# A change to a kernel

A Trainium2 kernel in Tile. Each change is traced through the code before it is run; then its result is given, and at the end why.

## The inputs

From the reference program:

~~~python
D_MODEL = 1024
BATCH = 1
SEQ = 256
DEPTH = 1
N_MEM = 256
ATTN_HEADS = 8
HEAD_DIM = 64
D_ATTN = ATTN_HEADS * HEAD_DIM
D_CONV = D_MODEL - D_ATTN
CONV_WIDTH = 31
Q_BLOCK = 128
MEM_HEADS = 4
MEM_HEAD_DIM = D_MODEL // MEM_HEADS
N_GROUPS = 4
EXPERTS_PER_GROUP = 8
N_EXPERTS = N_GROUPS * EXPERTS_PER_GROUP
TOP_K_IN_GROUP = 2
D_EXPERT = D_MODEL // 2
EPS = 1e-6
OFF_Q = 0
OFF_K = OFF_Q + D_ATTN
OFF_V = OFF_K + D_ATTN
OFF_F = OFF_V + D_ATTN
OFF_C = OFF_F + ATTN_HEADS
D_IN = OFF_C + 2 * D_CONV
kernel_name = "hybrid_fox_conformer_hmoe_block"
_drawn_inputs = setup_inputs
def setup_inputs(seed: int = 0) -> dict:
    key = jax.random.key(seed)
    ks = iter(jax.random.split(key, 32))
    f32 = jnp.float32
    def nrm(shape, fan_in):
        return jax.random.normal(next(ks), shape, f32) * (fan_in ** -0.5)
    def gain(shape):
        return 1.0 + 0.02 * jax.random.normal(next(ks), shape, f32)
    def small(shape):
        return 0.01 * jax.random.normal(next(ks), shape, f32)
    L = DEPTH
    return {
        "x": jax.random.normal(next(ks), (BATCH, SEQ, D_MODEL), f32),
        "mem": jax.random.normal(next(ks), (BATCH, N_MEM, D_MODEL), f32),
        "norm_mix_g": gain((L, D_MODEL)),
        "w_in": nrm((L, D_MODEL, D_IN), D_MODEL),
        "b_forget": jax.random.uniform(next(ks), (L, ATTN_HEADS), f32, 1.0, 6.0),
        "b_glu": small((L, 2 * D_CONV)),
        "w_dw": nrm((L, CONV_WIDTH, D_CONV), CONV_WIDTH),
        "b_dw": small((L, D_CONV)),
        "conv_ln_g": gain((L, D_CONV)),
        "conv_ln_b": small((L, D_CONV)),
        "attn_out_g": gain((L, D_ATTN)),
        "w_out": nrm((L, D_ATTN + D_CONV, D_MODEL), D_ATTN + D_CONV),
        "norm_mem_g": gain((L, D_MODEL)),
        "mem_norm_g": gain((L, D_MODEL)),
        "w_mq": nrm((L, D_MODEL, D_MODEL), D_MODEL),
        "w_mkv": nrm((L, D_MODEL, 2 * D_MODEL), D_MODEL),
        "w_mo": nrm((L, D_MODEL, D_MODEL), D_MODEL),
        "norm_ffn_g": gain((L, D_MODEL)),
        "w_route_group": nrm((L, D_MODEL, N_GROUPS), D_MODEL),
        "b_route_group": small((L, N_GROUPS)),
        "w_route_expert": nrm((L, N_GROUPS, D_MODEL, EXPERTS_PER_GROUP), D_MODEL),
        "b_route_expert": small((L, N_GROUPS, EXPERTS_PER_GROUP)),
        "w_gate": nrm((L, N_EXPERTS, D_MODEL, D_EXPERT), D_MODEL),
        "w_up": nrm((L, N_EXPERTS, D_MODEL, D_EXPERT), D_MODEL),
        "w_down": nrm((L, N_EXPERTS, D_EXPERT, D_MODEL), D_EXPERT),
        "final_g": gain((D_MODEL,)),
    }
def setup_inputs(seed=0):
    import zlib
    import numpy as np
    out = dict(_drawn_inputs(seed))
    spreads = {}
    factors = {'b_glu': 3.1,
     'b_dw': 3.665,
     'conv_ln_b': 4.497,
     'norm_mem_g': 4.624,
     'mem_norm_g': 5.375,
     'b_route_group': 25.176,
     'b_route_expert': 55.86,
     'final_g': 7.86,
     'norm_ffn_g': 8.0}
    for name, (base, spread) in spreads.items():
        noise = np.random.default_rng([zlib.crc32(name.encode()), seed]).standard_normal(out[name].shape)
        drawn = base * np.exp(spread * noise) if base else spread * noise
        out[name] = __import__('jax').numpy.asarray(drawn.astype(out[name].dtype))
    for name, factor in factors.items():
        out[name] = (out[name] * factor).astype(out[name].dtype)
    return out
~~~

## The kernel

This version passes the check below. Parts that the changes do not touch are left out, as marked.

~~~python
import math
from collections import deque
from contextlib import ExitStack
import concourse.bass as bass
import concourse.tile as tile
from concourse import mybir
from concourse.bass import ds
from concourse.masks import make_identity
F32 = mybir.dt.float32
F32R = mybir.dt.float32r
BF16 = mybir.dt.bfloat16
I32 = mybir.dt.int32
U32 = mybir.dt.uint32
AF = mybir.ActivationFunctionType
OP = mybir.AluOpType
AX = mybir.AxisListType
PSUM = bass.MemoryType.PSUM
P = 128
D = 1024
S = 256
NT = S // P
NJ = D // P
HEADS = 8
DA = 512
DC = 512
CW = 31
MH = 4
NG = 4
EPG = 8
NE = 32
DE = 512
EPS = 1e-6
CAP = 32
NITEM = 2 * S // CAP
NEG = -1.0e30
OFF_K = DA
OFF_V = 2 * DA
OFF_C = 3 * DA + HEADS
VF = 260
SLOT = 8 * VF
NTAP = 12
NPIECE = 6
AHEAD = 80
AHEAD_ATT = 150
NSLOT0 = 9
NSLOT1 = 4
NSLOT2 = 5
NSLOT3 = 4
NWARM = 7
class Ring:
    def __init__(self, tc):
        self.tc = tc
        self.nc = tc.nc
        self.size = {}
        self.first = 0
        self.todo = deque()
        self.free = deque()
        self.live = []
    def grow(self, stack, name, n, floats=2048):
        pool = stack.enter_context(self.tc.tile_pool(name=name, bufs=n, reuse_waits="tile"))
        self.size[pool] = floats
        self.free.extend([pool] * n)
        self.pump(self.first)
    def spare(self):
        pool = self.free.popleft()
        return pool.tile([P, self.size[pool]], F32, tag="w", name="spare")
    def queue(self, key, shape, src):
        self.todo.append((key, shape, src))
    def pump(self, limit=1000):
        while self.todo and self.free and limit:
            limit -= 1
            key, shape, src = self.todo.popleft()
            pool = self.free.popleft()
            n = math.prod(shape)
            assert n <= self.size[pool]
            t = pool.tile([P, self.size[pool]], F32, tag="w", name="w")
            v = t[:, :n]
            if len(shape) == 2:
                v = v.rearrange("p (a b) -> p a b", a=shape[0])
            self.nc.sync.dma_start(v, src)
            self.live.append((key, v, pool))
    def take(self, key):
        for e in self.live:
            if e[0] == key:
                self.live.remove(e)
                return e[1], e[2]
        raise KeyError(key)
    def done(self, pool):
        self.free.append(pool)
        self.pump()
def down_cols(g):
    return [(0, 512), (512, 512)] if g < NE // 4 - 1 else [(0, 512), (512, 256), (768, 256)]
def body(tc, a, out):
    nc = tc.nc
    V, A, G, T = nc.vector, nc.scalar, nc.gpsimd, nc.tensor
# ... lines 96 to 106 left out
    const = top.enter_context(tc.tile_pool(name="const", bufs=1))
    pre_ps = ExitStack()
    ps = pre_ps.enter_context(tc.tile_pool(name="ps", bufs=1, space=PSUM))
    pre = ExitStack()
    prec = pre.enter_context(tc.tile_pool(name="prec", bufs=1, side="right"))
    keep = top.enter_context(tc.tile_pool(name="keep", bufs=1))
    def mm_ps(name, shape=(P, 512)):
        return ps.tile(list(shape), F32, tag="mm", name=name, bufs=4)
    def sc_ps(name, shape=(P, 512)):
        return ps.tile(list(shape), F32, tag="sc", name=name, bufs=2)
    def tr_ps(name, shape=(P, 512)):
        return ps.tile(list(shape), F32, tag="tr", name=name, bufs=2)
    A.preload_act_table_set("natural_log_exp_and_others")
    X = const.tile([P, NT, D], F32, name="X")
    xv = x.rearrange("(i p) d -> p i d", p=P)
    gvec = {}
    def gain(nm, lay, key):
        t = (const if key == "norm_ffn_g" else prec).tile([P, NJ], F32, name="g_" + key)
        nc.sync.dma_start(t, a[nm][0].rearrange(lay, k=NJ))
        gvec[key] = t
    nc.sync.dma_start(X[:, 0], xv[:, 0])
    nc.sync.dma_start(X[:, 1], xv[:, 1])
    gain("norm_mix_g", "(p k) -> p k", "norm_mix_g")
    ident = const.tile([P, P], F32, name="ident")
    make_identity(nc, ident)
    eps_t = const.tile([P, 1], F32, name="eps_t")
    V.memset(eps_t, EPS)
    ones = const.tile([P, P], F32, name="ones")
    V.memset(ones, 1.0)
    onesd = prec.tile([P, P], F32, name="onesd")
    V.memset(onesd, 1.0 / DC)
    U = const.tile([P, P], F32, name="U")
    G.affine_select(out=U, in_=ones, pattern=[[1, P]], compare_op=OP.is_ge, fill=0.0,
                    base=0, channel_multiplier=-1)
    Ub = const.tile([P, P], BF16, name="Ub")
    G.tensor_copy(Ub, U)
    onesb = const.tile([P, P], BF16, name="onesb")
    G.memset(onesb, 1.0)
    cmask = prec.tile([P, 2 * P], F32, name="cmask")
    G.memset(cmask, 0.0)
    G.affine_select(out=cmask[:, P:], in_=cmask[:, P:], pattern=[[-1, P]], compare_op=OP.is_ge,
                    fill=NEG, base=0, channel_multiplier=1)
    iota32 = const.tile([P, NE], F32, name="iota32")
    G.iota(iota32, pattern=[[1, NE]], base=0, channel_multiplier=0,
           allow_small_or_imprecise_dtypes=True)
    iota1 = const.tile([P, CAP], F32, name="iota1")
    G.iota(iota1, pattern=[[1, CAP]], base=1, channel_multiplier=0,
           allow_small_or_imprecise_dtypes=True)
    WR = const.tile([P, NJ, 8 + NE], F32, name="WR")
    G.memset(WR, 0.0)
    BR = const.tile([P, 8 + NE], F32, name="BR")
    G.memset(BR, -3.0e38)
    iotag = const.tile([P, NG, EPG], F32, name="iotag")
    G.iota(iotag, pattern=[[1, NG], [0, EPG]], base=0, channel_multiplier=0,
           allow_small_or_imprecise_dtypes=True)
    bfor = prec.tile([P, HEADS], F32, name="bfor")
    pT = prec.tile([P, P], F32, name="pT")
    qTm = prec.tile([P, 20], F32, name="qTm")
    ring = Ring(tc)
    winv = w_in.rearrange("(p j) n -> p j n", j=NJ)
    wmqv = w_mq.rearrange("(k p) n -> p k n", p=P)
    wmkvv = w_mkv.rearrange("(p j) n -> p j n", j=NJ)
    woutv = w_out.rearrange("(k p) n -> p k n", p=P)
    wmov = w_mo.rearrange("(k p) n -> p k n", p=P)
    small = top.enter_context(tc.tile_pool(name="small", bufs=2))
    rings = ExitStack()
    ring.grow(rings, "ring0", NSLOT0, SLOT)
    def qcols(key, view, c0, n):
        ring.queue(key, (NJ, n), view[:, :, c0:c0 + n])
# ... lines 176 to 195 left out
    for h in range(2):
        for c in range(2):
            ring.queue(("mo", c, h), (4, 512), wmov[:, 4 * h:4 * h + 4, 512 * c:512 * c + 512])
    for g in range(NE // 4):
        for kind, w in (("eg", w_gate), ("eu", w_up)):
            for h in range(2):
                for q in range(4):
                    wv = w[4 * g + q].rearrange("(p j) f -> p j f", j=NJ)
                    ring.queue((kind, g, h, q), (4, DE), wv[:, 4 * h:4 * h + 4, :])
        for n, (c0, w) in enumerate(down_cols(g)):
            for q in range(4):
                wv = w_down[4 * g + q].rearrange("(p j) n -> p j n", j=4)
                ring.queue(("ed", g, n, q), (4, w), wv[:, :, c0:c0 + w])
    ring.pump(2)
    with tc.tile_pool(name="prm", bufs=1, side="right") as prm:
        prow = prm.tile([P, P], F32, name="prow")
        qrow = prm.tile([20, P], F32, name="qrow")
        nc.sync.dma_start(prow[0:124, :], a["w_dw"][0].rearrange("t (c p) -> (t c) p", p=P))
        nc.sync.dma_start(prow[124:128, :], a["b_dw"][0].rearrange("(c p) -> c p", p=P))
        nc.sync.dma_start(qrow[0:8, :], a["b_glu"][0].rearrange("(c p) -> c p", p=P))
        nc.sync.dma_start(qrow[8:12, :], a["conv_ln_g"][0].rearrange("(c p) -> c p", p=P))
        nc.sync.dma_start(qrow[12:16, :], a["conv_ln_b"][0].rearrange("(c p) -> c p", p=P))
        nc.sync.dma_start(qrow[16:20, :], a["attn_out_g"][0].rearrange("(c p) -> c p", p=P))
        t = tr_ps("prm_t")
        T.transpose(t[:, 0:P], prow, ident)
        T.transpose(t[:, P:P + 20], qrow, ident[0:20, 0:20])
        V.tensor_copy(pT, t[:, 0:P])
        V.tensor_copy(qTm, t[:, P:P + 20])
    b_dw = pT[:, 124:128]
    b_glu = qTm[:, 0:8]
    ln_g = qTm[:, 8:12]
    ln_b = qTm[:, 12:16]
    ao_g = qTm[:, 16:20]
    gain("mem_norm_g", "(p k) -> p k", "mem_norm_g")
    ring.pump(4)
    nc.sync.dma_start(bfor, a["b_forget"][0].partition_broadcast(P))
    gain("norm_mem_g", "(k p) -> p k", "norm_mem_g")
    gain("norm_ffn_g", "(p k) -> p k", "norm_ffn_g")
    gain("norm_ffn_g", "(k p) -> p k", "norm_ffn_g_b")
    nc.sync.dma_start(WR[:, :, 0:NG], a["w_route_group"][0].rearrange("(k p) g -> p k g", p=P))
    for g in range(NG):
        nc.sync.dma_start(WR[:, :, 8 + EPG * g:8 + EPG * (g + 1)],
# ... lines 238 to 240 left out
    ring.first = 1000
    ring.pump()
    def rsqrt(src, scale, shape, name, pool=None):
        pool = pool or small
        r = pool.tile(shape, F32, tag=name + "r", name=name + "r")
        A.activation(r, src, AF.Ln, scale=scale, bias=eps_t)
        A.activation(r, r, AF.Exp, scale=-0.5)
        v = pool.tile(shape, F32, tag=name + "v", name=name + "v")
        V.tensor_scalar(v, src, scale, EPS, op0=OP.mult, op1=OP.add)
        t = pool.tile(shape, F32, tag=name + "t", name=name + "t")
        V.tensor_mul(t, r, r)
        V.tensor_mul(t, t, v)
        V.tensor_scalar(t, t, -0.5, 1.5, op0=OP.mult, op1=OP.add)
        V.tensor_mul(r, r, t)
        return r
    def ssq(ss, src, eng):
        n = src.shape[1]
        if eng is A:
            junk = prec.tile([P, D], BF16, tag="junkA", name="junkA")
            A.activation(junk[:, :n], src, AF.Square, accum_out=ss)
        else:
            junk = prec.tile([P, D], BF16, tag="junkV", name="junkV")
            V.scalar_tensor_tensor(junk[:, :n], src, 1.0, src, op0=OP.mult, op1=OP.mult, accum_out=ss)
    def ssq_rstd(src, n, name):
        ss = small.tile([P, NT], F32, tag=name + "ss", name=name + "ss")
        for i in range(NT):
            ssq(ss[:, i:i + 1], src[:, i], V if i == 1 else A)
        return rsqrt(ss, 1.0 / n, [P, NT], name)
    memp = pre.enter_context(tc.tile_pool(name="memp", bufs=1, side="right"))
    kmT = memp.tile([P, NJ, S], F32, name="kmT")
    wsp = pre.enter_context(tc.tile_pool(name="wsp", bufs=NPIECE, side="right", reuse_waits="tile"))
    actA = pre.enter_context(tc.tile_pool(name="actA", bufs=1, side="right"))
    mid = ExitStack()
    actB = mid.enter_context(tc.tile_pool(name="actB", bufs=1, side="right"))
    vmp = mid.enter_context(tc.tile_pool(name="vmp", bufs=1, side="right"))
    vm = vmp.tile([P, NT, D], F32, name="vm")
    nsplit = [0]
    def split(v):
        m = v.shape[2]
        n = 2 * VF // m
        for k in range(0, v.shape[1], n):
            src = v[:, k:k + n]
            with tc.high_priority(AHEAD):
                hi = wsp.tile([P, 2 * VF], F32R, tag="WH", name="WH")[:, :n * m].rearrange("p (a b) -> p a b", a=n)
                lo = wsp.tile([P, 2 * VF], F32R, tag="WL", name="WL")[:, :n * m].rearrange("p (a b) -> p a b", a=n)
# ... lines 286 to 290 left out
    def mm3(o, L, R, first, last):
        T.matmul(o, L[0], R[0], start=first, stop=False)
        T.matmul(o, L[0], R[1], start=False, stop=False)
        T.matmul(o, L[1], R[0], start=False, stop=last)
    def act_pair(pool, name):
        return (pool.tile([P, NJ, S], F32R, tag="aH", name=name + "H"),
                pool.tile([P, NJ, S], F32R, tag="aL", name=name + "L"))
    def put_split(pair, j, src, g):
        A.activation(pair[0][:, j], src, AF.Copy, scale=g)
        V.scalar_tensor_tensor(pair[1][:, j], src, g, pair[0][:, j].bitcast(F32), op0=OP.mult, op1=OP.subtract)
    def transposed(pair, src, g, k0, k1, cols, name):
        for k2 in range(k0, k1, 2):
            t = tr_ps(name + "t", (P, 2, S))
            for kk in range(2):
                for i in range(NT):
                    T.transpose(t[:, kk, i * P:(i + 1) * P], src[:, i, cols(k2 + kk)], ident)
            for kk in range(2):
                put_split(pair, k2 + kk, t[:, kk], g[:, k2 + kk:k2 + kk + 1])
    def strided(j):
        return slice(j, None, NJ)
    def blocked(k):
        return slice(k * P, (k + 1) * P)
    def normed(src, dst):
        for i in range(NT):
            ss = small.tile([P, 1], F32, tag="nrmss", name="nrmss")
            ssq(ss, src[:, i], V if i == 1 else A)
            r = rsqrt(ss, 1.0 / D, [P, 1], "nrm1")
            if i == 0:
                V.tensor_scalar(dst[:, i], src[:, i], r, None, op0=OP.mult)
            else:
                A.activation(dst[:, i], src[:, i], AF.Copy, scale=r)
    def wstat(key, pair, name):
        w, pool = ring.take(key)
        o = [mm_ps(name, (P, S)) for _ in range(2)]
        for j, W in enumerate(split(w)):
            for b in range(2):
                bs = slice(b * P, (b + 1) * P)
                mm3(o[b], (W[0][:, bs], W[1][:, bs]), (pair[0][:, j], pair[1][:, j]), j == 0, j == NJ - 1)
        ring.done(pool)
        return o
    def astat(key, pair, n, name, outs=None, first=True, last=True, j0=0):
        w, pool = ring.take(key)
        if outs is None:
            outs = [mm_ps(name) for _ in range(NT)]
        nj = w.shape[1]
        for jj, W in enumerate(split(w)):
            for i in range(NT):
                ts_ = slice(i * P, (i + 1) * P)
                mm3(outs[i][:, :n], (pair[0][:, j0 + jj, ts_], pair[1][:, j0 + jj, ts_]), W,
                    first and jj == 0, last and jj == nj - 1)
        ring.done(pool)
        return outs
    attn = ExitStack()
    atp = attn.enter_context(tc.tile_pool(name="atp", bufs=1, side="right"))
    cvp = attn.enter_context(tc.tile_pool(name="cvp", bufs=1, side="right"))
    sel = atp.tile([P, HEADS, P], F32, name="sel")
    G.memset(sel, 0.0)
    for o_ in (0, 64):
        G.affine_select(out=sel, in_=sel, pattern=[[-1, HEADS], [0, P]], compare_op=OP.not_equal, fill=1.0,
                        base=-o_, channel_multiplier=1)
    cpad = atp.tile([P, NT, P], F32, name="cpad")
    G.memset(cpad, 0.0)
    normed(X, vm)
    hT = act_pair(actA, "h")
    transposed(hT, vm, gvec["norm_mix_g"], 0, NJ, strided, "h")
    mraw, mpool = ring.take(("mem", 0))
    normed(mraw, mraw)
    mT = act_pair(actB, "m")
    z = cvp.tile([P, 4, S + CW - 1], F32, name="z")
    V.memset(z[:, :, 0:CW - 1], 0.0)
    y = cvp.tile([P, 4, S], F32, name="y")
    def conv_taps(cb):
        acc = sc_ps("cacc", (P, S))
        V.tensor_scalar(acc, z[:, cb, 0:S], pT[:, cb:cb + 1], b_dw[:, cb:cb + 1], op0=OP.mult, op1=OP.add)
        for t in range(1, CW):
            dst = acc if t < CW - 1 else y[:, cb]
            V.scalar_tensor_tensor(dst, z[:, cb, t:t + S], pT[:, 4 * t + cb:4 * t + cb + 1], acc,
                                   op0=OP.mult, op1=OP.add)
            yield
    def all_taps():
        for cb in range(4):
            yield from conv_taps(cb)
    taps = all_taps()
    def some_taps(n):
        for _ in range(n):
            next(taps, None)
    def conv_chunk(c):
        pa = wstat(("ca", c), hT, "pa")
        pg = wstat(("cg", c), hT, "pg")
        for b in range(2):
            cb = 2 * c + b
            sg = cvp.tile([P, S], F32, tag="sg", name="sg", bufs=2)
            A.activation(sg, pg[b], AF.Sigmoid, bias=b_glu[:, 4 + cb:5 + cb])
            V.scalar_tensor_tensor(z[:, cb, CW - 1:], pa[b], b_glu[:, cb:cb + 1], sg, op0=OP.add, op1=OP.mult)
# ... lines 385 to 389 left out
    qT = atp.tile([P, 4, S], F32, name="qT")
    kT = atp.tile([P, 4, S], F32, name="kT")
    vS = atp.tile([P, NT, DA], F32, name="vS")
    fS = atp.tile([P, NT, HEADS], F32, name="fS")
# ... lines 394 to 411 left out
    ab = atp.tile([P, NT, HEADS], F32, name="ab")
    V.tensor_scalar(ab, fS, -1.0, None, op0=OP.mult)
    V.tensor_tensor(ab, ab, fS, op=OP.min)
    A.activation(ab, ab, AF.Exp)
    A.activation(ab, ab, AF.Ln, bias=1.0)
    lf = atp.tile([P, NT, HEADS], F32, name="lf")
    V.scalar_tensor_tensor(lf, fS, 0.0, ab, op0=OP.min, op1=OP.subtract)
    cps = tr_ps("cps")
    T.matmul(cps[:, 0:8], U, lf[:, 0], start=True, stop=True)
    T.matmul(cps[:, 8:16], ones, lf[:, 0], start=True, stop=False)
    T.matmul(cps[:, 8:16], U, lf[:, 1], start=False, stop=True)
    cS = atp.tile([P, NT, HEADS], F32, name="cS")
    V.tensor_copy(cS.rearrange("p i h -> p (i h)"), cps[:, 0:16])
    for o_ in (0, 64):
        V.tensor_scalar(cpad[:, :, o_:o_ + HEADS], cS, -1.0, None, op0=OP.mult)
    nct = tr_ps("nct")
    for i in range(NT):
        T.transpose(nct[:, i * P:(i + 1) * P], cpad[:, i], ident)
    ncT = atp.tile([P, S], F32, name="ncT")
    V.tensor_copy(ncT, nct[:, 0:S])
    att = atp.tile([P, NT, DA], F32, name="att")
    att_sum = [small.tile([P, HEADS], F32, tag="rs%d" % i, name="rs", bufs=1) for i in range(NT)]
    def att_scores(i, hq):
        nk = (i + 1) * P
        sp = [sc_ps("sp", (P, 2, S)) for _ in range(2)]
        for k in range(2):
            hp = 2 * hq + k
            for hh in range(2):
                r = slice(64 * hh, 64 * hh + 64)
                T.matmul(sp[hh][:, k, :nk], qT[r, hp, i * P:(i + 1) * P], kT[r, hp, 0:nk], start=True, stop=False)
            for hh in range(2):
                r = slice(64 * hh, 64 * hh + 64)
                T.matmul(sp[hh][:, k, :nk], sel[r, 2 * hp + hh], ncT[r, 0:nk], start=False, stop=True)
        res = []
        for hh in range(2):
            sb = atp.tile([P, 2, S], F32, tag="sb", name="sb", bufs=4)
            for k in range(2):
                h = 2 * (2 * hq + k) + hh
                V.scalar_tensor_tensor(sb[:, k, :nk], sp[hh][:, k, :nk], cS[:, i, h:h + 1],
                                       cmask[:, 2 * P - nk:], op0=OP.add, op1=OP.add)
            nm = small.tile([P, 2], F32, tag="nm", name="nm")
            V.tensor_reduce(nm, sb[:, :, :nk], AX.X, OP.max, negate=True)
            for k in range(2):
                h = 2 * (2 * hq + k) + hh
                A.activation(sb[:, k, :nk], sb[:, k, :nk], AF.Exp, bias=nm[:, k:k + 1],
                             accum_out=att_sum[i][:, h:h + 1])
            res.append(sb)
        return res
    po = {}
    def att_values(i, hq, sbs):
# ... lines 462 to 464 left out
        for hh in range(2):
# ... lines 466 to 469 left out
            pt = atp.tile([P, 2, 2, P], F32, tag="pt", name="pt", bufs=2)
# ... lines 471 to 476 left out
        if hq == 1:
            rr = small.tile([P, HEADS], F32, tag="rr", name="rr")
# ... lines 479 to 498 left out
    V.tensor_tensor(y, y, mu.unsqueeze(1).to_broadcast([P, 4, S]), op=OP.subtract)
# ... lines 500 to 505 left out
    V.tensor_tensor(y, y, lr.unsqueeze(1).to_broadcast([P, 4, S]), op=OP.mult)
# ... lines 507 to 514 left out
    def mem_values(c):
        os_ = astat(("mv", c, 0), mT, 512, "pmv", last=False)
        astat(("mv", c, 1), mT, 512, "pmv", outs=os_, first=False, j0=4)
        for i in range(NT):
            A.copy(vm[:, i, 512 * c:512 * c + 512], os_[i])
# ... lines 520 to 533 left out
    cr = mid.enter_context(tc.tile_pool(name="cr", bufs=2, side="right", reuse_waits="tile"))
    rm = ssq_rstd(X, D, "nrm")
    rsc = small.tile([P, NT], F32, name="rsc")
    V.tensor_scalar(rsc, rm, 1.0 / math.sqrt(D // MH), None, op0=OP.mult)
    oT = act_pair(actA, "oT")
    def cross_scores(h):
        o = wstat(("mq", h), h2, "pmq")
        qm = cr.tile([P, 2, S], F32, tag="qm", name="qm")
        for b in range(2):
            A.copy(qm[:, b], o[b])
        sp = sc_ps("csp", (P, NT, S))
# ... lines 545 to 547 left out
        nm = small.tile([P, NT], F32, tag="cnm", name="cnm")
        V.tensor_reduce(nm, sp, AX.X, OP.max, negate=True)
        V.tensor_mul(nm, nm, rsc)
        pr = cr.tile([P, NT, S], F32, tag="pr", name="pr")
        rs = small.tile([P, NT], F32, tag="crs", name="crs")
# ... lines 553 to 559 left out
    def cross_values(h, pr):
# ... lines 561 to 564 left out
        pt = cr.tile([P, NT, S], F32, tag="cpt", name="cpt")
# ... lines 566 to 584 left out
    ss2 = small.tile([P, NT, 2], F32, name="ss2")
# ... lines 586 to 599 left out
    def rtile(n, name, dt=F32):
        return keep.tile([P, NT, n], dt, name=name)
    lp = [sc_ps("lp") for _ in range(NT)]
    for k in range(NJ):
        for i in range(NT):
            T.matmul(lp[i][:, 0:8 + NE], tT[:, k, i * P:(i + 1) * P], WR[:, k], start=k == 0, stop=k == NJ - 1)
    ss = small.tile([P, NT], F32, name="ss")
    V.tensor_add(ss, ss2[:, :, 0], ss2[:, :, 1])
    r2 = rsqrt(ss, 1.0 / D, [P, NT], "r2", keep)
    lg = rtile(8 + NE, "lg")
    for i in range(NT):
        V.scalar_tensor_tensor(lg[:, i], lp[i][:, 0:8 + NE], r2[:, i:i + 1], BR, op0=OP.mult, op1=OP.add)
    lgb = keep.tile([P, 8 + NE], BF16, name="lgb")
    A.copy(lgb, lg[:, 1])
    def keep_warm(n):
        t = sc_ps("warm", (8 + NE, 512))
        for _ in range(n):
            T.matmul(t, lgb, onesb.unsqueeze(1).to_broadcast([P, 4, P]), start=True, stop=True)
    key = keep.tile([P, NT, NE], F32, name="key")
    GT = keep.tile([P, NT, NE], F32, name="GT")
    gm, gi = rtile(8, "gm"), rtile(8, "gi", U32)
    for i in range(NT):
        V.max(gm[:, i], lg[:, i, 0:8])
        V.max_index(gi[:, i], gm[:, i], lg[:, i, 0:8])
    gidx = rtile(1, "gidx")
    V.tensor_copy(gidx, gi[:, :, 0:1])
    el = rtile(NE, "el")
    for i in range(NT):
        V.tensor_scalar(el[:, i], iotag.rearrange("p g e -> p (g e)"), gidx[:, i], NEG, op0=OP.not_equal, op1=OP.mult)
    V.tensor_add(el, el, lg[:, :, 8:])
    em, ei = rtile(8, "em"), rtile(8, "ei", U32)
    for i in range(NT):
        V.max(em[:, i], el[:, i])
        V.max_index(ei[:, i], em[:, i], el[:, i])
    ids = rtile(2, "ids")
    V.tensor_copy(ids, ei[:, :, 0:2])
    M = rtile(NE, "M", BF16)
    for i in range(NT):
        V.tensor_scalar(M[:, i], iota32, ids[:, i, 0:1], None, op0=OP.is_equal)
        V.scalar_tensor_tensor(M[:, i], iota32, ids[:, i, 1:2], M[:, i], op0=OP.is_equal, op1=OP.add)
    keep_warm(NWARM)
    pp = sc_ps("pp")
    T.matmul(pp[:, 0:NE], Ub, M[:, 0], start=True, stop=True)
    T.matmul(pp[:, NE:2 * NE], onesb, M[:, 0], start=True, stop=False)
    T.matmul(pp[:, NE:2 * NE], Ub, M[:, 1], start=False, stop=True)
    V.tensor_tensor(key.rearrange("p i e -> p (i e)"), pp[:, 0:2 * NE], M.rearrange("p i e -> p (i e)"), op=OP.mult)
    pre.close()
    pre_ps.close()
    mo = top.enter_context(tc.tile_pool(name="moe", bufs=1, side="right", reuse_waits="tile"))
    ring.grow(rings, "ring3", NSLOT3)
    ps2 = top.enter_context(tc.tile_pool(name="ps2", bufs=4, space=PSUM, reuse_waits="tile"))
    psY = top.enter_context(tc.tile_pool(name="psY", bufs=1, space=PSUM, reuse_waits="tile"))
    gff = gvec["norm_ffn_g"]
    def e_ps(name, shape=(P, 512)):
        return ps2.tile(list(shape), F32, tag="e", name=name)
    Yp = [[psY.tile([P, 512], F32, name="Y%d%d" % (i, n)) for n in range(2)] for i in range(NT)]
    def pick_mats(key_v, n, eng):
        w = n // CAP
        Sv = mo.tile([P, NT, n], F32, tag="S", name="S")
        SR = mo.tile([P, NT, n], F32, tag="SR", name="SR")
        V.tensor_tensor(Sv.rearrange("p i (q c) -> p (i q) c", c=CAP),
                        iota1.unsqueeze(1).to_broadcast([P, NT * w, CAP]),
                        key_v.unsqueeze(2).to_broadcast([P, NT * w, CAP]), op=OP.is_equal)
        A.activation(SR[:, 0], Sv[:, 0], AF.Copy, scale=r2[:, 0:1])
        eng.tensor_scalar(SR[:, 1], Sv[:, 1], r2[:, 1:2], None, op0=OP.mult)
        return Sv, SR
    def gate_mats(Sv, g_v, n):
        w = n // CAP
        GS = mo.tile([P, NT, n], F32, tag="GS", name="GS")
        V.tensor_tensor(GS.rearrange("p i (q c) -> p (i q) c", c=CAP),
                        Sv.rearrange("p i (q c) -> p (i q) c", c=CAP),
                        g_v.unsqueeze(2).to_broadcast([P, NT * w, CAP]), op=OP.mult)
        return GS
    def gather(SR, n):
        tg = mo.tile([P, NJ, n], F32, tag="tg", name="tg", bufs=2)
        for jb in range(2):
            t = e_ps("tgp", (P, 4, n))
            for j in range(4):
                for i in range(NT):
                    T.matmul(t[:, j], X[:, i, 4 * jb + j::NJ], SR[:, i], start=i == 0, stop=i == NT - 1)
            V.tensor_tensor(tg[:, 4 * jb:4 * jb + 4], t,
                            gff[:, 4 * jb:4 * jb + 4].unsqueeze(2).to_broadcast([P, 4, n]), op=OP.mult)
        return tg
    def put_back(GS, n):
        t = e_ps("GSp", (P, NT, P))
        for i in range(NT):
            T.transpose(t[0:n, i], GS[:, i], ident)
        GST = mo.tile([n, NT, P], F32, tag="GST", name="GST", bufs=2)
        V.tensor_copy(GST, t[0:n])
        return GST
    def hidden_T(pg, pu, n):
        sg = mo.tile([n, DE], F32, tag="sgm", name="sgm")
        A.activation(sg, pg[0:n], AF.Silu)
        V.tensor_mul(sg, sg, pu[0:n])
        t = e_ps("hTp", (P, 4, n))
        for j in range(4):
            T.transpose(t[:, j], sg[:, j::4], ident[0:n, 0:n])
        hTt = mo.tile([P, 4, n], F32, tag="hT", name="hT", bufs=2)
        A.copy(hTt, t)
        return hTt
    def combine(pd, n, GST, outs, w, first=False, last=False):
        yd = mo.tile([n, 512], F32, tag="yd", name="yd", bufs=2)
        ins = A.copy(yd[:, :w], pd[0:n, :w])
        for i in range(NT):
            T.matmul(outs[i], GST[:, i], yd[:, :w], start=first, stop=last)
        return ins
    def Ycols(c0, w):
        return [Yp[i][c0 // 512][:, c0 % 512:c0 % 512 + w] for i in range(NT)]
    def compact(v, g, tag):
        t = mo.tile([P, NT, 4], F32, tag=tag, name=tag)
        V.tensor_copy(t, v[:, :, 4 * g:4 * g + 4])
        return t.rearrange("p i q -> p (i q)")
    def start_group(g):
        Sv, SR = pick_mats(compact(key, g, "kc"), P, G)
        GS = gate_mats(Sv, compact(GT, g, "gc"), P)
        return gather(SR, P), put_back(GS, P)
    def overflow_table():
        pn = e_ps("pn")
        for i in range(NT):
            T.matmul(pn[:, 0:NE], onesb, M[:, i], start=i == 0, stop=i == NT - 1)
        nE = keep.tile([P, NE], F32, name="nE")
        V.tensor_copy(nE, pn[:, 0:NE])
        nb_ = keep.tile([P, NE], F32, name="nb_")
        V.tensor_scalar(nb_, nE, float(CAP), None, op0=OP.is_gt)
        for b in range(2, S // CAP):
            V.scalar_tensor_tensor(nb_, nE, float(CAP * b), nb_, op0=OP.is_gt, op1=OP.add)
        en = keep.tile([P, NE], F32, name="en")
        V.tensor_tensor_scan(en, ones[:, 0:NE], nb_, 0.0, op0=OP.mult, op1=OP.add)
        ntot = keep.tile([P, 1], I32, name="ntot")
        V.tensor_copy(ntot, en[:, NE - 1:NE])
        thr = keep.tile([P, NITEM], F32, name="thr")
        eidx = keep.tile([P, NITEM], I32, name="eidx")
        cmp_ = mo.tile([P, NITEM, NE], F32, tag="sgm", name="cmp_")
        it = iota32[:, 0:NITEM]
        enb = en.unsqueeze(1).to_broadcast([P, NITEM, NE])
        V.tensor_tensor(cmp_, enb, it.unsqueeze(2).to_broadcast([P, NITEM, NE]), op=OP.is_le)
        ef = keep.tile([P, NITEM], F32, name="ef")
        V.tensor_reduce(ef, cmp_, AX.X, OP.add)
        V.tensor_scalar(ef, ef, float(NE - 1), None, op0=OP.min)
        V.tensor_copy(eidx, ef)
        V.tensor_tensor(cmp_, cmp_, enb, op=OP.mult)
        V.tensor_reduce(ef, cmp_, AX.X, OP.max)
        V.tensor_sub(thr, it, ef)
        V.tensor_scalar(thr, thr, 1.0, float(CAP), op0=OP.add, op1=OP.mult)
        return ntot, eidx, thr
    def overflow(ntot, eidx, thr):
        ow = [ring.spare() for _ in range(2)]
        nv = nc.values_load(ntot[0:1, 0:1], min_val=0, max_val=NITEM)
        with tc.If(nv > 0):
            with tc.For_i(0, nv, 1) as it_:
                er = nc.values_load(eidx[0:1, ds(it_, 1)], min_val=0, max_val=NE - 1)
                kv = mo.tile([P, NT], F32, tag="kc", name="okv")
                gv = mo.tile([P, NT], F32, tag="gc", name="ogv")
                V.tensor_copy(kv.unsqueeze(2), key[:, :, ds(er, 1)])
                V.tensor_copy(gv.unsqueeze(2), GT[:, :, ds(er, 1)])
                V.tensor_tensor(kv, kv, thr[:, ds(it_, 1)].to_broadcast([P, NT]), op=OP.subtract)
                Sv, SR = pick_mats(kv, CAP, G)
                tg = gather(SR, CAP)
                GST = put_back(gate_mats(Sv, gv, CAP), CAP)
                pgu = []
                for w in (w_gate, w_up):
                    o = e_ps("oo")
                    for h in range(2):
                        wt_ = ow[h][:, :2048].rearrange("p (j f) -> p j f", j=4)
                        nc.sync.dma_start(wt_, w[ds(er, 1)].rearrange("o (p j) f -> p (o j) f", j=NJ)[:, 4 * h:4 * h + 4])
                        for jj in range(4):
                            j = 4 * h + jj
                            T.matmul(o[0:CAP], tg[:, j], wt_[:, jj], start=j == 0, stop=j == NJ - 1,
                                     tile_position=(0, 0))
                    pgu.append(o)
                hh = hidden_T(pgu[0], pgu[1], CAP)
                for n in range(2):
                    o = e_ps("od")
                    wt_ = ow[n][:, :2048].rearrange("p (j f) -> p j f", j=4)
                    nc.sync.dma_start(wt_, w_down[ds(er, 1)].rearrange("o (p j) n -> p (o j) n", j=4)[
                        :, :, 512 * n:512 * n + 512])
                    for j in range(4):
                        T.matmul(o[0:CAP], hh[:, j], wt_[:, j], start=j == 0, stop=j == 3, tile_position=(0, 0))
                    combine(o, CAP, GST, Ycols(512 * n, 512), 512)
    fin = {}
    slices = [(0, 512), (512, 256), (768, 256)]
    def out_slice(s, outs, base):
        c0, w = slices[s]
        cs = slice(c0, c0 + w)
        for i in range(NT):
            V.tensor_add(fin["Z"][:, i, cs], outs[i], base[:, i, cs])
            junk = mo.tile([P, 512], F32, tag="sgm", name="fjunk")
            A.activation(junk[:, :w], fin["Z"][:, i, cs], AF.Square, accum_out=fin["ss"][:, i, s:s + 1])
            V.tensor_mul(fin["Z"][:, i, cs], fin["Z"][:, i, cs], fg[:, cs])
    SR0 = pick_mats(compact(key, 0, "kc"), P, V)
    tg0 = gather(SR0[1], P)
# ... lines 791 to 799 left out
    gtop = rtile(1, "gtop")
    V.reciprocal(gtop, gsum)
    den, wt = rtile(1, "den"), rtile(2, "wt")
    V.tensor_scalar(den, dl, 1.0, None, op0=OP.add)
    V.reciprocal(den, den)
    V.tensor_mul(wt[:, :, 0:1], gtop, den)
    V.tensor_mul(wt[:, :, 1:2], wt[:, :, 0:1], dl)
    G2 = rtile(NE, "G2")
    for i in range(NT):
        V.tensor_scalar(GT[:, i], iota32, ids[:, i, 0:1], wt[:, i, 0:1], op0=OP.is_equal, op1=OP.mult)
        V.tensor_scalar(G2[:, i], iota32, ids[:, i, 1:2], wt[:, i, 1:2], op0=OP.is_equal, op1=OP.mult)
    V.tensor_add(GT, GT, G2)
    state = (tg0, put_back(gate_mats(SR0[0], compact(GT, 0, "gc"), P), P))
    NGR = NE // 4
    table = None
    for g in range(NGR):
        tg, GST = state
        pgu = []
        for kind in ("eg", "eu"):
            o = e_ps(kind)
            for h in range(2):
                ws = [ring.take((kind, g, h, q)) for q in range(4)]
                for jj in range(4):
                    j = 4 * h + jj
                    for q in range(4):
                        T.matmul(o[32 * q:32 * q + 32], tg[:, j, 32 * q:32 * q + 32], ws[q][0][:, jj],
                                 start=j == 0, stop=j == NJ - 1, tile_position=(0, 32 * q))
                for q in range(4):
                    ring.done(ws[q][1])
            pgu.append(o)
        hh = hidden_T(pgu[0], pgu[1], P)
# ... lines 831 to 833 left out
        if last:
# ... lines 835 to 837 left out
            fin["ss"] = keep.tile([P, NT, 3], F32, name="fss")
# ... lines 839 to 864 left out
    Z = fin["Z"]
    ov_ = out[0].rearrange("(i p) d -> p i d", p=P)
    rr = []
    for i in range(NT):
        r = keep.tile([P, 1], F32, name="fr%d" % i)
        V.tensor_reduce(r, fin["ss"][:, i], AX.X, OP.add)
        A.activation(r, r, AF.Sqrt, scale=1.0 / D, bias=eps_t)
# ... lines 872 to 883 left out
NAMES = ["x", "mem", "norm_mix_g", "w_in", "b_forget", "b_glu", "w_dw", "b_dw", "conv_ln_g", "conv_ln_b",
# ... lines 885 to 887 left out
def kernel(**inputs):
# ... lines 889 to 894 left out
    for name in NAMES:
        v = _np.ascontiguousarray(inputs[name])
        arrays["in_" + name] = v
        aps[name] = nc.dram_tensor("in_" + name, v.shape, mybir.dt.from_np(v.dtype), kind="ExternalInput").ap()
    o = nc.dram_tensor("out_0_dram", (1, S, D), F32, kind="ExternalOutput").ap()
# ... lines 900 to 904 left out
~~~

## The check

Each version is built for the chip and then run in the instruction-level simulator with its race detector on. The run must end, and the outputs must be finite and agree with the reference within bounds. A version can fail by a data race, a semaphore race, a deadlock, NaN or inf, wrong values, a read of memory that it has not written, or a refusal by the build. The simulator fills memory that was never written with NaN and refuses most reads of bytes that still belong to an earlier tile. Tile gives a tile its slot at its first write; tiles of one tag take their slots in the order in which the code first writes them, while other ready work may be reordered; a deadlock over slots is found when the kernel is built.

## Change 1, to the kernel above

~~~diff
--- before.py
+++ after.py
@@ -42,11 +42,12 @@
 NPIECE = 6
 AHEAD = 80
 AHEAD_ATT = 150
-NSLOT0 = 9
+NSLOT0 = 8
 NSLOT1 = 4
-NSLOT2 = 5
-NSLOT3 = 4
+NSLOT2 = 6
+NSLOT3 = 5
 NWARM = 7
+NWARM0 = 16
 class Ring:
     def __init__(self, tc):
         self.tc = tc
@@ -116,7 +117,7 @@
         return ps.tile(list(shape), F32, tag="sc", name=name, bufs=2)
     def tr_ps(name, shape=(P, 512)):
         return ps.tile(list(shape), F32, tag="tr", name=name, bufs=2)
-    A.preload_act_table_set("natural_log_exp_and_others")
+    A.preload_act_table(AF.Sqrt)
     X = const.tile([P, NT, D], F32, name="X")
     xv = x.rearrange("(i p) d -> p i d", p=P)
     gvec = {}
@@ -131,32 +132,33 @@
     make_identity(nc, ident)
     eps_t = const.tile([P, 1], F32, name="eps_t")
     V.memset(eps_t, EPS)
-    ones = const.tile([P, P], F32, name="ones")
+    ones = prec.tile([P, P], F32, name="ones")
     V.memset(ones, 1.0)
     onesd = prec.tile([P, P], F32, name="onesd")
     V.memset(onesd, 1.0 / DC)
-    U = const.tile([P, P], F32, name="U")
+    U = prec.tile([P, P], F32, name="U")
     G.affine_select(out=U, in_=ones, pattern=[[1, P]], compare_op=OP.is_ge, fill=0.0,
                     base=0, channel_multiplier=-1)
     Ub = const.tile([P, P], BF16, name="Ub")
     G.tensor_copy(Ub, U)
     onesb = const.tile([P, P], BF16, name="onesb")
     G.memset(onesb, 1.0)
-    cmask = prec.tile([P, 2 * P], F32, name="cmask")
-    G.memset(cmask, 0.0)
-    G.affine_select(out=cmask[:, P:], in_=cmask[:, P:], pattern=[[-1, P]], compare_op=OP.is_ge,
-                    fill=NEG, base=0, channel_multiplier=1)
+    def keep_warm(lhs, n):
+        t = sc_ps("warm")
+        for _ in range(n):
+            T.matmul(t[0:lhs.shape[1]], lhs, onesb.unsqueeze(1).to_broadcast([P, 4, P]), start=True, stop=True)
+    keep_warm(onesb, NWARM0)
     iota32 = const.tile([P, NE], F32, name="iota32")
     G.iota(iota32, pattern=[[1, NE]], base=0, channel_multiplier=0,
            allow_small_or_imprecise_dtypes=True)
     iota1 = const.tile([P, CAP], F32, name="iota1")
     G.iota(iota1, pattern=[[1, CAP]], base=1, channel_multiplier=0,
            allow_small_or_imprecise_dtypes=True)
-    WR = const.tile([P, NJ, 8 + NE], F32, name="WR")
+    WR = prec.tile([P, NJ, 8 + NE], F32, name="WR")
     G.memset(WR, 0.0)
-    BR = const.tile([P, 8 + NE], F32, name="BR")
+    BR = prec.tile([P, 8 + NE], F32, name="BR")
     G.memset(BR, -3.0e38)
-    iotag = const.tile([P, NG, EPG], F32, name="iotag")
+    iotag = prec.tile([P, NG, EPG], F32, name="iotag")
     G.iota(iotag, pattern=[[1, NG], [0, EPG]], base=0, channel_multiplier=0,
            allow_small_or_imprecise_dtypes=True)
     bfor = prec.tile([P, HEADS], F32, name="bfor")
@@ -207,20 +209,14 @@
                 wv = w_down[4 * g + q].rearrange("(p j) n -> p j n", j=4)
                 ring.queue(("ed", g, n, q), (4, w), wv[:, :, c0:c0 + w])
     ring.pump(2)
-    with tc.tile_pool(name="prm", bufs=1, side="right") as prm:
-        prow = prm.tile([P, P], F32, name="prow")
-        qrow = prm.tile([20, P], F32, name="qrow")
-        nc.sync.dma_start(prow[0:124, :], a["w_dw"][0].rearrange("t (c p) -> (t c) p", p=P))
-        nc.sync.dma_start(prow[124:128, :], a["b_dw"][0].rearrange("(c p) -> c p", p=P))
-        nc.sync.dma_start(qrow[0:8, :], a["b_glu"][0].rearrange("(c p) -> c p", p=P))
-        nc.sync.dma_start(qrow[8:12, :], a["conv_ln_g"][0].rearrange("(c p) -> c p", p=P))
-        nc.sync.dma_start(qrow[12:16, :], a["conv_ln_b"][0].rearrange("(c p) -> c p", p=P))
-        nc.sync.dma_start(qrow[16:20, :], a["attn_out_g"][0].rearrange("(c p) -> c p", p=P))
-        t = tr_ps("prm_t")
-        T.transpose(t[:, 0:P], prow, ident)
-        T.transpose(t[:, P:P + 20], qrow, ident[0:20, 0:20])
-        V.tensor_copy(pT, t[:, 0:P])
-        V.tensor_copy(qTm, t[:, P:P + 20])
+    prow = prec.tile([P, P], F32, name="prow")
+    qrow = prec.tile([20, P], F32, name="qrow")
+    nc.sync.dma_start(prow[0:124, :], a["w_dw"][0].rearrange("t (c p) -> (t c) p", p=P))
+    nc.sync.dma_start(prow[124:128, :], a["b_dw"][0].rearrange("(c p) -> c p", p=P))
+    nc.sync.dma_start(qrow[0:8, :], a["b_glu"][0].rearrange("(c p) -> c p", p=P))
+    nc.sync.dma_start(qrow[8:12, :], a["conv_ln_g"][0].rearrange("(c p) -> c p", p=P))
+    nc.sync.dma_start(qrow[12:16, :], a["conv_ln_b"][0].rearrange("(c p) -> c p", p=P))
+    nc.sync.dma_start(qrow[16:20, :], a["attn_out_g"][0].rearrange("(c p) -> c p", p=P))
     b_dw = pT[:, 124:128]
     b_glu = qTm[:, 0:8]
     ln_g = qTm[:, 8:12]
@@ -313,12 +309,11 @@
     def normed(src, dst):
         for i in range(NT):
             ss = small.tile([P, 1], F32, tag="nrmss", name="nrmss")
-            ssq(ss, src[:, i], V if i == 1 else A)
-            r = rsqrt(ss, 1.0 / D, [P, 1], "nrm1")
-            if i == 0:
-                V.tensor_scalar(dst[:, i], src[:, i], r, None, op0=OP.mult)
-            else:
-                A.activation(dst[:, i], src[:, i], AF.Copy, scale=r)
+            ssq(ss, src[:, i], A)
+            A.activation(ss, ss, AF.Sqrt, scale=1.0 / D, bias=eps_t)
+            r = small.tile([P, 1], F32, tag="nrmr1", name="nrmr1")
+            V.reciprocal(r, ss)
+            V.tensor_scalar(dst[:, i], src[:, i], r, None, op0=OP.mult)
     def wstat(key, pair, name):
         w, pool = ring.take(key)
         o = [mm_ps(name, (P, S)) for _ in range(2)]
@@ -341,18 +336,17 @@
         ring.done(pool)
         return outs
     attn = ExitStack()
+    dram = attn.enter_context(tc.tile_pool(name="dram", bufs=1, space=bass.MemoryType.DRAM))
     atp = attn.enter_context(tc.tile_pool(name="atp", bufs=1, side="right"))
     cvp = attn.enter_context(tc.tile_pool(name="cvp", bufs=1, side="right"))
-    sel = atp.tile([P, HEADS, P], F32, name="sel")
-    G.memset(sel, 0.0)
-    for o_ in (0, 64):
-        G.affine_select(out=sel, in_=sel, pattern=[[-1, HEADS], [0, P]], compare_op=OP.not_equal, fill=1.0,
-                        base=-o_, channel_multiplier=1)
-    cpad = atp.tile([P, NT, P], F32, name="cpad")
-    G.memset(cpad, 0.0)
     normed(X, vm)
     hT = act_pair(actA, "h")
     transposed(hT, vm, gvec["norm_mix_g"], 0, NJ, strided, "h")
+    t = tr_ps("prm_t")
+    T.transpose(t[:, 0:P], prow, ident)
+    T.transpose(t[:, P:P + 20], qrow, ident[0:20, 0:20])
+    V.tensor_copy(pT, t[:, 0:P])
+    V.tensor_copy(qTm, t[:, P:P + 20])
     mraw, mpool = ring.take(("mem", 0))
     normed(mraw, mraw)
     mT = act_pair(actB, "m")
@@ -422,13 +416,18 @@
     T.matmul(cps[:, 8:16], U, lf[:, 1], start=False, stop=True)
     cS = atp.tile([P, NT, HEADS], F32, name="cS")
     V.tensor_copy(cS.rearrange("p i h -> p (i h)"), cps[:, 0:16])
-    for o_ in (0, 64):
-        V.tensor_scalar(cpad[:, :, o_:o_ + HEADS], cS, -1.0, None, op0=OP.mult)
     nct = tr_ps("nct")
-    for i in range(NT):
-        T.transpose(nct[:, i * P:(i + 1) * P], cpad[:, i], ident)
-    ncT = atp.tile([P, S], F32, name="ncT")
-    V.tensor_copy(ncT, nct[:, 0:S])
+    T.transpose(nct[0:NT * HEADS, 0:P], cS.rearrange("p i h -> p (i h)"), ident)
+    ncT = atp.tile([NT * HEADS, P], F32, name="ncT")
+    A.activation(ncT, nct[0:NT * HEADS, 0:P], AF.Copy, scale=-1.0)
+    cdram = dram.tile([NT, HEADS, P], F32, name="cdram")
+    nc.scalar.dma_start(cdram.rearrange("i h p -> (i h) p"), ncT)
+    ncb = atp.tile([P, HEADS, 3, P], F32, name="ncb")
+    for i in range(NT):
+        nc.scalar.dma_start(ncb[:, :, 1 + i], cdram[i].partition_broadcast(P))
+    for b in (2, 0):
+        G.affine_select(out=ncb[:, :, b], in_=ncb[:, :, max(b, 1)], pattern=[[0, HEADS], [-1, P]],
+                        compare_op=OP.is_ge, fill=NEG, base=0, channel_multiplier=1)
     att = atp.tile([P, NT, DA], F32, name="att")
     att_sum = [small.tile([P, HEADS], F32, tag="rs%d" % i, name="rs", bufs=1) for i in range(NT)]
     def att_scores(i, hq):
@@ -438,17 +437,14 @@
             hp = 2 * hq + k
             for hh in range(2):
                 r = slice(64 * hh, 64 * hh + 64)
-                T.matmul(sp[hh][:, k, :nk], qT[r, hp, i * P:(i + 1) * P], kT[r, hp, 0:nk], start=True, stop=False)
-            for hh in range(2):
-                r = slice(64 * hh, 64 * hh + 64)
-                T.matmul(sp[hh][:, k, :nk], sel[r, 2 * hp + hh], ncT[r, 0:nk], start=False, stop=True)
+                T.matmul(sp[hh][:, k, :nk], qT[r, hp, i * P:(i + 1) * P], kT[r, hp, 0:nk], start=True, stop=True)
         res = []
         for hh in range(2):
             sb = atp.tile([P, 2, S], F32, tag="sb", name="sb", bufs=4)
             for k in range(2):
                 h = 2 * (2 * hq + k) + hh
                 V.scalar_tensor_tensor(sb[:, k, :nk], sp[hh][:, k, :nk], cS[:, i, h:h + 1],
-                                       cmask[:, 2 * P - nk:], op0=OP.add, op1=OP.add)
+                                       ncb[:, h, i:2 * i + 1].rearrange("p b k -> p (b k)"), op0=OP.add, op1=OP.add)
             nm = small.tile([P, 2], F32, tag="nm", name="nm")
             V.tensor_reduce(nm, sb[:, :, :nk], AX.X, OP.max, negate=True)
             for k in range(2):
@@ -611,10 +607,6 @@
         V.scalar_tensor_tensor(lg[:, i], lp[i][:, 0:8 + NE], r2[:, i:i + 1], BR, op0=OP.mult, op1=OP.add)
     lgb = keep.tile([P, 8 + NE], BF16, name="lgb")
     A.copy(lgb, lg[:, 1])
-    def keep_warm(n):
-        t = sc_ps("warm", (8 + NE, 512))
-        for _ in range(n):
-            T.matmul(t, lgb, onesb.unsqueeze(1).to_broadcast([P, 4, P]), start=True, stop=True)
     key = keep.tile([P, NT, NE], F32, name="key")
     GT = keep.tile([P, NT, NE], F32, name="GT")
     gm, gi = rtile(8, "gm"), rtile(8, "gi", U32)
@@ -637,7 +629,7 @@
     for i in range(NT):
         V.tensor_scalar(M[:, i], iota32, ids[:, i, 0:1], None, op0=OP.is_equal)
         V.scalar_tensor_tensor(M[:, i], iota32, ids[:, i, 1:2], M[:, i], op0=OP.is_equal, op1=OP.add)
-    keep_warm(NWARM)
+    keep_warm(lgb, NWARM)
     pp = sc_ps("pp")
     T.matmul(pp[:, 0:NE], Ub, M[:, 0], start=True, stop=True)
     T.matmul(pp[:, NE:2 * NE], onesb, M[:, 0], start=True, stop=False)
@@ -671,7 +663,7 @@
                         g_v.unsqueeze(2).to_broadcast([P, NT * w, CAP]), op=OP.mult)
         return GS
     def gather(SR, n):
-        tg = mo.tile([P, NJ, n], F32, tag="tg", name="tg", bufs=2)
+        tg = mo.tile([P, NJ, n], F32, tag="tg", name="tg")
         for jb in range(2):
             t = e_ps("tgp", (P, 4, n))
             for j in range(4):
@@ -680,11 +672,12 @@
             V.tensor_tensor(tg[:, 4 * jb:4 * jb + 4], t,
                             gff[:, 4 * jb:4 * jb + 4].unsqueeze(2).to_broadcast([P, 4, n]), op=OP.mult)
         return tg
-    def put_back(GS, n):
+    def put_back(GS, n, GST=None):
         t = e_ps("GSp", (P, NT, P))
         for i in range(NT):
             T.transpose(t[0:n, i], GS[:, i], ident)
-        GST = mo.tile([n, NT, P], F32, tag="GST", name="GST", bufs=2)
+        if GST is None:
+            GST = mo.tile([n, NT, P], F32, tag="GST", name="GST")
         V.tensor_copy(GST, t[0:n])
         return GST
     def hidden_T(pg, pu, n):
@@ -712,7 +705,7 @@
     def start_group(g):
         Sv, SR = pick_mats(compact(key, g, "kc"), P, G)
         GS = gate_mats(Sv, compact(GT, g, "gc"), P)
-        return gather(SR, P), put_back(GS, P)
+        return gather(SR, P), GS
     def overflow_table():
         pn = e_ps("pn")
         for i in range(NT):
@@ -724,7 +717,7 @@
         for b in range(2, S // CAP):
             V.scalar_tensor_tensor(nb_, nE, float(CAP * b), nb_, op0=OP.is_gt, op1=OP.add)
         en = keep.tile([P, NE], F32, name="en")
-        V.tensor_tensor_scan(en, ones[:, 0:NE], nb_, 0.0, op0=OP.mult, op1=OP.add)
+        V.tensor_tensor_scan(en, onesb[:, 0:NE], nb_, 0.0, op0=OP.mult, op1=OP.add)
         ntot = keep.tile([P, 1], I32, name="ntot")
         V.tensor_copy(ntot, en[:, NE - 1:NE])
         thr = keep.tile([P, NITEM], F32, name="thr")
@@ -743,7 +736,7 @@
         V.tensor_scalar(thr, thr, 1.0, float(CAP), op0=OP.add, op1=OP.mult)
         return ntot, eidx, thr
     def overflow(ntot, eidx, thr):
-        ow = [ring.spare() for _ in range(2)]
+        ow = [ring.spare() for _ in range(3)]
         nv = nc.values_load(ntot[0:1, 0:1], min_val=0, max_val=NITEM)
         with tc.If(nv > 0):
             with tc.For_i(0, nv, 1) as it_:
@@ -755,7 +748,7 @@
                 V.tensor_tensor(kv, kv, thr[:, ds(it_, 1)].to_broadcast([P, NT]), op=OP.subtract)
                 Sv, SR = pick_mats(kv, CAP, G)
                 tg = gather(SR, CAP)
-                GST = put_back(gate_mats(Sv, gv, CAP), CAP)
+                GST = put_back(gate_mats(Sv, gv, CAP), CAP, ow[2][0:CAP, 0:NT * P].rearrange("p (i t) -> p i t", i=NT))
                 pgu = []
                 for w in (w_gate, w_up):
                     o = e_ps("oo")
@@ -809,11 +802,12 @@
         V.tensor_scalar(GT[:, i], iota32, ids[:, i, 0:1], wt[:, i, 0:1], op0=OP.is_equal, op1=OP.mult)
         V.tensor_scalar(G2[:, i], iota32, ids[:, i, 1:2], wt[:, i, 1:2], op0=OP.is_equal, op1=OP.mult)
     V.tensor_add(GT, GT, G2)
-    state = (tg0, put_back(gate_mats(SR0[0], compact(GT, 0, "gc"), P), P))
+    state = (tg0, gate_mats(SR0[0], compact(GT, 0, "gc"), P))
     NGR = NE // 4
     table = None
     for g in range(NGR):
-        tg, GST = state
+        tg, GS = state
+        GST = put_back(GS, P)
         pgu = []
         for kind in ("eg", "eu"):
             o = e_ps(kind)
~~~

### Trace

1. Inventory, in diff order.
- Constants: ring0 9→8 slots, ring2 5→6, ring3 4→5; `NWARM0=16`.
- Sqrt table preload.
- `ones`, `U`, `WR`, `BR`, `iotag` go from `const` to `prec`; `cmask` is removed.
- `keep_warm(lhs, n)` is defined early, on PSUM tag `sc`.
- `prow`/`qrow` go to `prec`; their transposes come after `transposed(hT…)`.
- `normed` uses Sqrt and reciprocal.
- A DRAM pool is added; `sel`/`cpad` are removed.
- `ncT` becomes [16,128]; `cdram` and `ncb` [128,8,3,128] are new.
- The second score matmul is dropped; the mask comes from `ncb`.
- `tg` and `GST` have one buffer; `put_back` moves to the head of the group loop.
- The scan reads `onesb`; overflow takes three spares.

2. Space, as differences.
- Attention: ring0 −8320, const −2592, prec +2592 (512+512+1280+160+128), `cmask` −1024 against `prow`+`qrow` +1024. atp: −4096 −1024 −1024 +512 +12288 = +6656. Net −1664 B.
- Cross phase, once ring2 is open: −8320+8192 = −128 B.
- MoE: rings −8320+16384 = +8064, const −2592, `tg` −4096, `GST` −1024: +352 B. `small` loses three `nrm1` tags and gains `nrmr1`, about −128 B at 32 B padding. Net about +224 B.
- MoE absolute: const 9536, 8·8320+15·8192 = 189440, `mo` 18496: 217472 B before `keep` and `small`. The earlier version gives 12128+181376+23616 = 217120 B. Both exceed 208 KiB (212992 B), if every ring is then open. The Trainium skill's SBUF page makes the difference from 224 KiB (229376 B) a SWDGE descriptor carveout; the earlier version passes, so a limit above 212992 is consistent. The room left under 229376 is about 11.9 KB before `keep` (roughly 3 KB) and `small`. Where `Z` and `fg` live is left out, so the total cannot be completed. Growth is a few hundred bytes; this stays a modest risk.

3. Do ring slots run out or mismatch? A 260-column item needs 2080 floats, which only ring0 offers. The queue order at lines 176 to 195 and the grow sites of ring1 and ring2 are left out, so nothing is concluded about the assertion. In the MoE, a group uses 16 gate/up items and 8 down items; the last uses 16+12 = 28. With 23 slots, at most 5 of those 28 are unissued when group 7 begins. After its 16 gate/up slots return, 5 are pumped and 11 are free, enough for three spares. The call site is left out.

4. Are moved constants read after `pre.close()`? `U` and `ones` feed `cps`, `WR` feeds `lp`, `BR` feeds `lg`, `iotag` feeds `el`; all precede the close. The late reader of `ones` was the scan, now `onesb[:, 0:NE]`, 1.0 in bf16, exact, in `const`. A VectorE stream is converted to fp32 internally, and both inputs start at partition 0.

5. `keep_warm(onesb, 16)`: `onesb` is written by `G.memset` earlier. The output is t[0:128], 4·128 = 512 fp32, one bank. Each matmul starts and stops, and nobody reads it. The second call has lhs [128,40], giving t[0:40]. `pp` then starts its own tile with `start=True`. PSUM count stays mm 4 + sc 2 + tr 2 = 8 banks.

6. Parameters: `prow` rows 0:124 and 124:128 and `qrow` 0:8, 8:12, 12:16, 16:20 are complete. `b_dw`, `b_glu` and the others are only views when created. Printed readers, `conv_taps` and `conv_chunk`, are traced after the copies into `pT` and `qTm`; the `transposed` call ahead of the copies uses only `gvec`. Written first.

7. `normed`: `ss` = Σx², then sqrt(ss/1024+1e-6), then reciprocal, then multiply. `eps_t` is set earlier. The skill's ScalarE page measures Sqrt at up to 58 ULP, about 7e-6 relative. That is a row scale error far below normal bounds, though a near-tie in routing could flip in principle. In-place `normed(mraw, mraw)` reads the whole row for `ss` before scaling it. Reusing `junkA` for both rows is an ordinary slot reuse.

8. The bias path. `cS` as [128,16] has column 8i+h. Its transpose gives nct[0:16,0:128], and `ncT` is that times −1. `ncT` [16,128] matches `(i h) p`. For i=0 the broadcast fills block 1, for i=1 block 2, each [128,8,128]. Does the DRAM read see the write? The skill's DMA page says the queue does not order them and a completion wait is needed. `cdram` is a pool tile, so the write through its view and the reads of `cdram[i]` are tracked accesses and get that wait. That closes it.

9. Mask: b=2 runs first, in place, keeping p−k ≥ 0. Then b=0 reads block max(0,1)=1, never masked. No block is unwritten: 0 by the select, 1 by DMA, 2 by DMA and the select. GpSimd touches only SBUF here. Query tile 0 takes `[0:1]`, masked keys 0..127, 128 wide = nk. Query tile 1 takes `[1:3]`, plain keys 0..127 and masked diagonal keys 128..255, 256 wide = nk. Replacing by NEG rather than adding leaves −1e30 plus small finite terms; exp gives 0. Head h=2(2hq+k)+hh equals 2hp+hh of the removed selector.

10. Removing the second matmul: the first now has `stop=True`. Both k halves of one `sp` tile use `start=True`; k=1 clears bits in the bank but not data, and nothing accumulates onto k=0 afterwards. This is safer than before. VectorE still has one PSUM input, `sp`. Whether left-out lines name `sel` or `cpad` cannot be seen.

11. Slot cycles with one `tg` and `GST`. `tg` of g is last read by the `eu` matmuls. The `start_group` call is left out, but a call after `hidden_T` frees it first. `GST` of g is written at the head of g, after every `combine` of g−1 has been issued, so its slot is released by earlier work. `GS` of g+1 lives until the next head. Overflow also allocates tag `GS`, which would only matter between those points; in a last group no successor `GS` is waiting. Its own `GST` goes to `ow[2][0:32, 0:256]`, a view [32,2,128] written by `put_back` before `combine`, so the group's live `GST` is not displaced. Tag `e` gets GSp, eg, eu in order; GSp is evacuated by VectorE, within four slots.

12. Group 0: `SR0[0]` is `Sv`, `gate_mats` fills `GS` after `GT` is complete, and the loop head transposes it. The tuple unpacking agrees with `start_group` returning `(tg, GS)`.

13. Weighing: no fault follows from the printed lines. The riskiest new access is the DRAM round trip into `ncb`, closed by the tracked `cdram` tile. The remaining doubts are a few hundred more bytes in the MoE phase and the left-out call sites. The forecast is a pass.

Verdict before the run: it passes the check (chance of passing: 77 in 100).

### Result

The version passed the check.

## Why change 1 passed

A near version deadlocked:

~~~text
DeadlockException: Deadlock detected!
Tile GST_4521 (needed by I-4458, BassTileConditionalBlock from kernel.py::740) is waiting for a slot of tag 'GST' (without tag= or offset=, a tile's tag is its name) of pool 'moe' (bufs=1); all of that tag's slots are held by GST_4354.
If the tiles on a line above must be live at the same time, raise bufs= for their tag or give some of them another tag.
  line 893, in kernel: with _tile.TileContext(nc) as tc:
~~~

From that version to this one:

~~~diff
--- before.py
+++ after.py
@@ -673,9 +673,10 @@
                             gff[:, 4 * jb:4 * jb + 4].unsqueeze(2).to_broadcast([P, 4, n]), op=OP.mult)
         return tg
-    def put_back(GS, n):
+    def put_back(GS, n, GST=None):
         t = e_ps("GSp", (P, NT, P))
         for i in range(NT):
             T.transpose(t[0:n, i], GS[:, i], ident)
-        GST = mo.tile([n, NT, P], F32, tag="GST", name="GST")
+        if GST is None:
+            GST = mo.tile([n, NT, P], F32, tag="GST", name="GST")
         V.tensor_copy(GST, t[0:n])
         return GST
@@ -736,5 +737,5 @@
         return ntot, eidx, thr
     def overflow(ntot, eidx, thr):
-        ow = [ring.spare() for _ in range(2)]
+        ow = [ring.spare() for _ in range(3)]
         nv = nc.values_load(ntot[0:1, 0:1], min_val=0, max_val=NITEM)
         with tc.If(nv > 0):
@@ -748,5 +749,5 @@
                 Sv, SR = pick_mats(kv, CAP, G)
                 tg = gather(SR, CAP)
-                GST = put_back(gate_mats(Sv, gv, CAP), CAP)
+                GST = put_back(gate_mats(Sv, gv, CAP), CAP, ow[2][0:CAP, 0:NT * P].rearrange("p (i t) -> p i t", i=NT))
                 pgu = []
                 for w in (w_gate, w_up):
~~~

The weak place is the single `GST` slot. `put_back(GS, P)` at the head of a group fills it, and that group's `combine` matmuls read it. `overflow` builds another transposed gate matrix inside `tc.If`, which Tile schedules as one unit.

In the near version that matrix also came from tag `GST`. The message says `GST_4521`, needed by conditional block I-4458, waits for a slot of pool `moe` (bufs=1) held by `GST_4354`. Likely `GST_4354` is the last group's matrix, with a `combine` still to come after the block; the call sites are left out.

Here `overflow` takes `range(3)` spares and passes `ow[2][0:CAP, 0:NT * P]` to `put_back`. `if GST is None:` skips the allocation, so the block asks for no `GST` slot. The view takes 256 floats on 32 partitions of a slot with at least 2048. The earlier kernel was protected by `bufs=2` on `GST`.

The deciding rule, from the message: tiles that must be live together need as many slots of their tag. Moving the ordinary `put_back` to the loop head likewise keeps the next group's `GST` out of the current group.

The trace in hindsight. The forecast was right. Step 11 decided it: the overflow matrix goes to `ow[2]`, so "the group's live `GST` is not displaced". Recounted: 217472 B against 217120 B, 11904 B left under 229376 B, 28 items against 23 slots with 11 free, and the `ncb` slices `[0:1]` and `[1:3]`.

Step 13 names the DRAM round trip as riskiest, while the near run broke at the slot step 11 closed. Step 11's order of `combine` and `start_group`, and step 3's three spares, rested on left-out call sites. The pass settles the space doubt, those call sites, and whether unseen lines still name `sel` or `cpad`, for build and simulator only; a chip was not run.

To carry over. When a change cuts a tag to one buffer, find every allocation of that tag, those inside a `tc.If` block included, and check that none is made while an earlier tile of the tag still has a reader after the block.
